# A change to a kernel

A Trainium2 kernel in Tile. Each change is traced through the code before it is run; then its result is given, and at the end why.

## The inputs

From the reference program:

~~~python
D_MODEL = 1024
BATCH = 1
SEQ = 512
DEPTH = 2
N_A_LAYERS = DEPTH // 2
N_B_LAYERS = DEPTH - N_A_LAYERS
CONV_WIDTH = 3
D_FF = 2816
N_HEADS = 8
QK_NOPE_DIM = 128
QK_ROPE_DIM = 64
V_HEAD_DIM = 128
Q_LORA_RANK = 512
KV_LORA_RANK = 256
ROPE_THETA = 10000.0
RMS_EPS = 1e-6
Q_BLOCK = 128
DEPTH_2 = 1
HEAD_DIM = 64
A_GROUPS = 4
A_WIDTH = A_GROUPS * HEAD_DIM
CHUNK = 128
B_HEADS = 6
B_WIDTH = B_HEADS * HEAD_DIM
DIL_PAIRS = ((128, 1), (512, 4), (2048, 16))
C_HEADS_PER_GROUP = 2
C_GROUPS = len(DIL_PAIRS)
C_HEADS = C_GROUPS * C_HEADS_PER_GROUP
C_WIDTH = C_HEADS * HEAD_DIM
C_DILATIONS = tuple(d for (w, d) in DIL_PAIRS for _ in range(C_HEADS_PER_GROUP))
N_OFFSETS = DIL_PAIRS[0][0] // DIL_PAIRS[0][1] + 1
MIX_WIDTH = A_WIDTH + B_WIDTH + C_WIDTH
IN_WIDTH = 2 * A_WIDTH + 3 * B_WIDTH + 3 * C_WIDTH
EPS = 1e-6
N_MOD = 6
_drawn_inputs = setup_inputs
def setup_inputs(seed=0):
    out = dict(first_inputs(seed))
    for name, value in second_inputs(seed + 1).items():
        if name != "x":
            out[name + "_2"] = value
    return out
def setup_inputs(seed=0):
    import zlib
    import numpy as np
    out = dict(_drawn_inputs(seed))
    spreads = {}
    factors = {'b_mix_norm': 8.0,
     'b_q_norm': 8.0,
     'kv_in_norm': 8.0,
     'kv_norm': 8.0,
     'ffn_norm': 2.939,
     'g_sgu_2': 5.374,
     'conv_b_2': 4.281,
     'b_sp_2': 2.811}
    for name, (base, spread) in spreads.items():
        noise = np.random.default_rng([zlib.crc32(name.encode()), seed]).standard_normal(out[name].shape)
        drawn = base * np.exp(spread * noise) if base else spread * noise
        out[name] = __import__('jax').numpy.asarray(drawn.astype(out[name].dtype))
    for name, factor in factors.items():
        out[name] = (out[name] * factor).astype(out[name].dtype)
    return out
~~~

## The kernel

This version passes the check below. Parts that the changes do not touch are left out, as marked.

~~~python
import math
from contextlib import ExitStack
import numpy as np
import concourse.bacc as bacc
import concourse.bass as bass
import concourse.tile as tile
from concourse import mybir
from concourse.bass_utils import run_bass_kernel_spmd
F32 = mybir.dt.float32
F32R = mybir.dt.float32r
I32 = mybir.dt.int32
AF = mybir.ActivationFunctionType
ALU = mybir.AluOpType
PSUM = bass.MemoryType.PSUM
P = 128
T = 512
D = 1024
KC = D // P
FF = 2816
FC = FF // P
HALF = FC // 2
SLAB = 2048
PIECE = 1408
# ... lines 24 to 37 left out
class Builder:
    def __init__(self, ctx, tc, dr, out):
        self.tc, self.nc, self.dr, self.out = tc, tc.nc, dr, out
        nc = self.nc
        self.ctx = ctx
        self.const = self.pool("const", 1)
        self.wraw = self.pool("wraw", 2)
        self.wsp = self.pool("wsp", 2)
        self.tmp = self.pool("tmp", 1)
        self.small = self.pool("small", 2)
        nc.scalar.preload_act_table(AF.Silu)
        self.par = self.const.tile([P, NPAR], F32, name="par")
        self.ident = self.const.tile([P, P], F32, name="ident")
# ... lines 51 to 56 stand in the diff
        nc.vector.memset(self.mhalf, -0.5)
        self.h = [self.const.tile([P, T], F32, name=f"h{c}") for c in range(KC)]
    def pool(self, name, bufs, ctx=None, **k):
        return (ctx or self.ctx).enter_context(
            self.tc.tile_pool(name=name, bufs=bufs, reuse_waits="tile", **k))
    def p(self, name, i, n=1):
        o = PARAMS[name] + i
        return self.par[:, o:o + n]
    def ps(self, tag="ps", bufs=None):
        return (self.stat if tag == "st" else self.psum).tile([P, T], F32, tag=tag, name=tag, bufs=bufs)
    def t(self, tag="t", bufs=None, pool=None, dt=F32, n=T):
        return (pool or self.ph).tile([P, n], dt, tag=tag, name=tag, bufs=bufs)
# ... lines 69 to 79 left out
    def split(self, src, pool, tag, scale=None, view=None, eng=None):
        nc = self.nc
        hi = pool.tile([P, T], F32R, tag=tag, name=tag + "h")
        lo = pool.tile([P, T], F32R, tag=tag, name=tag + "l")
        self.split_to(src, hi, lo, scale, view, eng)
        return hi, lo
    def split_to(self, src, hi, lo, scale=None, view=None, eng=None):
        nc = self.nc
        view = view or (lambda t: t)
        vh, vl = view(hi), view(lo)
        if eng is not None:
            eng.tensor_copy(vh, src)
        elif scale is None:
            nc.scalar.copy(vh, src)
        else:
            nc.scalar.activation(vh, src, AF.Identity, scale=scale)
        vf = view(hi.bitcast(F32))
        if scale is None:
            nc.vector.tensor_tensor(vl, src, vf, ALU.subtract)
        else:
            nc.vector.scalar_tensor_tensor(vl, src, scale, vf, ALU.mult, ALU.subtract)
    def slab(self, src, piece, pool=None):
        nc = self.nc
        n = src.shape[-1]
        raw = self.wraw.tile([P, SLAB], F32, tag="raw", name="raw")
        nc.sync.dma_start(raw[:, :n], src)
        for o in range(0, n, piece):
            hi = (pool or self.wsp).tile([P, piece if pool else PIECE], F32R, tag="whi", name="whi")
            lo = (pool or self.wsp).tile([P, piece if pool else PIECE], F32R, tag="wlo", name="wlo")
            m = min(piece, n - o)
# ... lines 110 to 116 stand in the diff
        mm(ps, wl, xh, start=False, stop=False)
        mm(ps, wh, xl, start=False, stop=last)
    def add3(self, ps, wh, wl, xh, xl, first=False):
        for a, b in ((wh, xh), (wl, xh), (wh, xl)):
            self.nc.tensor.matmul(ps, a, b, start=first, stop=True, skip_group_check=not first)
            first = False
    def gemm(self, w, xs, evac, slabs=None, group=1, m=0):
        kc = len(xs)
        for s in (slabs if slabs is not None else range(w.shape[0])):
            for hi, lo in self.slab(w[s], group * kc * P):
                for g in range(group):
                    ps = self.ps()
                    for k in range(kc):
                        o = (g * kc + k) * P
                        self.mm3(ps, hi[:, o:o + P], lo[:, o:o + P], *xs[k], k == 0, k == kc - 1)
                    evac(m, ps)
                    m += 1
    def gemm_first(self, w, xs, evac, n):
        ps = [self.ps() for _ in range(n)]
        for k, (xh, xl) in enumerate(xs):
            (hi, lo), = self.slab(w[k], n * P)
            for m in range(n):
                o = slice(m * P, m * P + P)
                self.mm3(ps[m], hi[:, o], lo[:, o], xh, xl, k == 0, k == KC - 1)
        for m in range(n):
# ... lines 142 to 169 stand in the diff
        with self.tc.issue_after(self.log_exp.ins):
            return self.nc.scalar.activation(*args, **kw)
    def sumsq(self, acc, s, first, scale=1.0):
        nc = self.nc
        if first:
            nc.scalar.activation(acc, s, AF.Square, scale=scale)
        else:
            sq = self.t("sq", 2, self.tmp)
            nc.scalar.activation(sq, s, AF.Square, scale=scale)
            nc.vector.tensor_tensor(acc, acc, sq, ALU.add)
    def token_sum(self, *accs):
        ps = self.ps("st", 1)
        for b in range(4):
            for i, acc in enumerate(accs):
                self.nc.tensor.matmul(ps[:, 2 * b:2 * b + 1], acc[:, b * P:(b + 1) * P], self.ones,
                                      start=i == 0, stop=i == len(accs) - 1)
# ... lines 186 to 192 stand in the diff
        ms = self.s4("ms")
        if by is None:
            nc.vector.tensor_scalar(ms, ss, 1.0 / dim, EPS, ALU.mult, ALU.add)
        else:
            nc.vector.scalar_tensor_tensor(ms, ss, 1.0 / dim, by, ALU.mult, ALU.mult)
            nc.vector.tensor_scalar(ms, ms, EPS, None, ALU.add)
        return self.rsqrt(ms)
    def rms_factor(self, srcs, dim):
        acc = self.t("acc", 1, self.tmp)
        for i, s in enumerate(srcs[:-1]):
            self.sumsq(acc, s, i == 0)
        last = self.t("sq", 2, self.tmp)
# ... lines 205 to 210 left out
    def bcast(self, r4, copy=True):
        nc = self.nc
        ps = self.ps("st", 1)
# ... lines 214 to 218 left out
        rb = self.t("rb", 2, self.tmp)
        nc.vector.tensor_copy(rb, ps)
        return rb
    def conv(self, x, w, i, n, bias=None):
        nc = self.nc
        y = self.t("cv", 3)
        if bias is None:
            nc.scalar.activation(y, x, AF.Identity, scale=self.p(w, 2 * n + i))
        else:
            nc.scalar.activation(y, x, AF.Identity, scale=self.p(w, 2 * n + i), bias=bias)
# ... lines 229 to 232 left out
    def add_h(self, m, ps, s=slice(0, T)):
        self.nc.vector.tensor_tensor(self.h[m][:, s], ps, self.h[m][:, s], ALU.add)
    def add_gated(self, gate):
        def add(m, ps, s=slice(0, T)):
            self.nc.vector.scalar_tensor_tensor(self.h[m][:, s], ps, self.mod[:, gate + m:gate + m + 1],
                                                self.h[m][:, s], ALU.mult, ALU.add)
# ... lines 239 to 245 stand in the diff
            add(m, ps, s)
            n = s.stop - s.start
            for i, (acc, scale) in enumerate(zip(self.accs, scales)):
                k = 1.0 if scale is None else self.p(scale, m)
                if m == 0:
                    nc.scalar.activation(acc[:, s], self.h[m][:, s], AF.Square, scale=k)
                    continue
                if m == KC - 1:
                    sq = self.t("last", 2, self.tmp, n=256)
                else:
                    sq = self.t("sq", 2, self.tmp)[:, :n]
                nc.scalar.activation(sq, self.h[m][:, s], AF.Square, scale=k)
                if m == KC - 1:
                    self.lasts[i, s.start // 256] = sq
                else:
# ... lines 261 to 269 stand in the diff
            self.nc.tensor.matmul(self.st[:, c], self.accs[i][:, t:t + P], self.ones, start=True, stop=False)
            self.nc.tensor.matmul(self.st[:, c], self.lasts[i, half][:, b * P:b * P + P], self.ones,
                                  start=False, stop=True)
# ... lines 273 to 281 stand in the diff
        self.half_bcast(half, self.rsqrt(ms, 2))
    def half_factors(self, half):
        nc = self.nc
        s1, s2 = self.half_sums(half), self.half_sums(half, 1)
        m1, ms, f = self.s4("m1", 2), self.s4("ms2", 2), self.s4("m2", 2)
# ... lines 287 to 294 stand in the diff
        nc = self.nc
        xs = []
        def chunks():
            for c in range(KC):
                start = self.tc.tile_snap_priority()
                nc.sync.dma_start(self.h[c], self.dr["xT"][c])
                xs.append(self.split(self.h[c], self.xs, "xs", self.p("a_mix", c)))
                yield xs[-1]
            nc.sync.dma_start(self.ident, self.dr["ident"])
            nc.sync.dma_start(self.par[:, 32:], self.dr["params"][:, 32:])
            with self.before(start):
                st["rb"] = self.bcast(self.rms_factor(self.h, D))
                st["r2"] = self.t("r2", 1)
                self.begun = nc.vector.tensor_tensor(st["r2"], st["rb"], st["rb"], ALU.mult)
        ys = []
        st = {}
        def evac(m, ps):
            if m % 3 == 0:
                st["t"] = self.t("si", 2)
                nc.vector.tensor_tensor(st["t"], ps, st["r2"], ALU.mult)
            elif m % 3 == 1:
                x = self.t("e", 2)
                nc.vector.tensor_tensor(x, ps, st["t"], ALU.mult)
                st["y"] = self.conv(x, "a_conv", m // 3, KC)
            else:
                b = self.t("si", 2)
                nc.vector.tensor_tensor(b, ps, st["rb"], ALU.mult)
                nc.vector.tensor_tensor(b, b, st["y"], ALU.mult)
                ys.append(self.split(b, self.hid, "hid"))
# ... lines 324 to 330 stand in the diff
            ys = []
            st = {}
            def evac(m, ps, half=half, ys=ys, st=st):
                j = half * HALF + m // 2
                ch = j + (m % 2) * FC
                if rb is not None:
                    e = self.t("e", 2)
                    nc.vector.tensor_tensor(e, ps, rb, ALU.mult)
                    y = self.conv(e, f"ffn_conv{i}", ch, 2 * FC)
                else:
                    y = self.conv(ps, f"ffn_conv{i}", ch, 2 * FC, self.p("convb2", ch))
                if m % 2 == 0:
                    st["s"] = self.t("si", 2)
                    nc.scalar.activation(st["s"], y, AF.Silu)
                else:
                    nc.vector.tensor_tensor(y, y, st["s"], ALU.mult)
                    ys.append(self.split(y, self.hid, "hid"))
                    if work is not None:
                        next(work, None)
                        if half and m < 4:
                            next(work, None)
            if first is None or half:
                self.gemm(up, xs, evac, range(half * HALF, half * HALF + HALF))
            else:
                xs = self.gemm_halves(first, xs, evac)
                self.gemm(up, xs, evac, range(2, HALF), m=4)
            o = half * KC
            if done is None or half == 0:
# ... lines 359 to 366 stand in the diff
        nc.sync.dma_start(ca, self.dr["c"].to_broadcast([P, D]))
        nc.scalar.activation(ca, ca, AF.Silu)
        for i in steps:
            w = self.ph.tile([P, D], F32, tag="ada", name="ada", bufs=2)
            nc.sync.dma_start(w, self.dr["w_ada"][i])
            with self.tc.issue_after(self.begun.ins):
                nc.vector.scalar_tensor_tensor(w, w, 1.0, ca, ALU.mult, ALU.mult, accum_out=self.mod[:, i:i + 1])
            yield
# ... lines 375 to 380 left out
        nc.vector.tensor_tensor(self.mgain[:, :8], self.p("final", 0, 8), self.p("g_mix", 0, 8), ALU.mult)
        nc.vector.tensor_tensor(self.mgain[:, :8], self.mgain[:, :8], self.mod[:, 8:16], ALU.mult)
        nc.vector.tensor_tensor(self.mgain[:, 8:], self.p("g_ffn", 0, 8), self.mod[:, 32:40], ALU.mult)
    def latent(self, w, r4, rr, g, dim, ctx, extra=None):
        nc = self.nc
        n = dim // P
        acc = self.t("acc", 1, self.tmp)
        cs = []
        def evac(m, ps):
# ... lines 390 to 392 left out
            nc.scalar.activation(c, ps, AF.Identity, scale=self.p(g, m))
            self.sumsq(acc, ps, m == 0)
            cs.append(c)
        self.gemm(self.dr[w], ctx, evac)
        f = self.factor(self.token_sum(acc), dim, rr)
        fb = self.bcast(self.mul4(f, r4, "f4"))
        res = []
        for c in cs:
            nc.vector.tensor_tensor(c, c, fb, ALU.mult)
            res.append(self.split(c, self.lat, "lat"))
        return res
    def swap(self, x):
        sw = self.t("rb", 2, self.tmp)
        for o in range(0, P, 64):
# ... lines 407 to 421 stand in the diff
            self.lat = self.pool("lat", 12, ctx, side="right")
            keep = self.pool("keep_b", 2, ctx, side="right")
            cons = self.pool("const_b", 1, ctx, side="right")
            cos, sin = self.load("cos1", cons), self.load("sin1", cons)
            mask = self.load("mask_b", cons)
            kr = []
            with ExitStack() as c1:
                self.xs = self.pool("xs_b", 16, c1)
                self.ph = self.pool("ph_b1", 1, c1)
# ... lines 431 to 434 left out
                r4 = self.rms_factor(self.h, D)
                rb = self.bcast(r4)
                rr = self.mul4(r4, r4, "rr")
                xq = self.norm_split("b_mix", xq_pool)
# ... lines 439 to 445 stand in the diff
            with ExitStack() as c2:
                v_pool = self.pool("v", 8, c2)
                k_pool, q_pool, r_pool = self.pool("k", 8, c2), self.pool("q", 8, c2), self.pool("r", 4, c2)
                self.ph = self.pool("ph_b2", 2, c2)
                o_pool = self.pool("o", 8, c2)
                self.psum = self.pool("psum_b2", 2, c2, space=PSUM)
                def project(pr):
                    (wh, wl), = self.slab(self.dr["w_ukv"][pr], 1024)
                    ks, vs, qs = [], [], []
                    for i in range(2):
                        ps = self.ps()
                        for k in range(2):
                            o = (2 * i + k) * P
                            self.mm3(ps, wh[:, o:o + P], wl[:, o:o + P], *ckv[k], k == 0, k == 1)
                        ks.append(self.split(ps, k_pool, "k"))
                    for b in range(4):
                        ps = self.ps()[:, :256]
                        for k in range(2):
                            o = 512 + 256 * k
                            ch, cl = (t[:, b * P:(b + 1) * P] for t in ckv[k])
                            self.mm3(ps, ch, cl, wh[:, o:o + 256], wl[:, o:o + 256], k == 0, k == 1)
                        v = v_pool.tile([P, T], F32R, tag="v", name="v")
                        self.split_to(ps, v[:, :256], v[:, 256:])
                        vs.append(v)
                    for i, (wh, wl) in enumerate(self.slab(self.dr["w_uq"][pr], 512)):
                        ps = self.ps()
                        for k in range(4):
                            o = k * P
                            self.mm3(ps, wh[:, o:o + P], wl[:, o:o + P], *cq[k], k == 0, k == 3)
# ... lines 475 to 481 stand in the diff
                ready = project(0)
                for pr in range(4):
                    ks, vs, qs, qr = ready
                    start = self.tc.tile_snap_priority()
                    if pr < 3:
                        ready = project(pr + 1)
                    outs = []
                    with self.before(start):
                        for i in range(2):
                            r = slice(64 * i, 64 * i + 64)
                            outs.append(self.attend(qs[i], (qr[0][r], qr[1][r]), ks[i], (krh[r], krl[r]),
                                                    [(v[:, i * P:(i + 1) * P], v[:, 256 + i * P:256 + (i + 1) * P])
                                                     for v in vs], mask, o_pool))
                    self.gemm(self.dr["w_o"], outs, self.add_h, (pr,), 4)
    def attend(self, q, qr, k, kr, vs, mask, o_pool):
        nc = self.nc
        scale = 192 ** -0.5
        regions = [(0, 0), (1, 0), (2, 0), (2, 256)]
        pts = [self.ps("pt", 3) for _ in range(3)]
        for b in range(4):
# ... lines 502 to 513 left out
            for j in range(b + 1):
                t, o = regions[j]
                o += (b - j) * P
                nc.tensor.transpose(pts[t][:, o:o + P], s[:, j * P:(j + 1) * P], self.ident)
        ph = [self.ph.tile([P, T], F32R, tag="pth", name="pth", bufs=5) for _ in range(3)]
        pl = [self.ph.tile([P, T], F32R, tag="ptl", name="ptl", bufs=5) for _ in range(3)]
        for i, n in enumerate((512, 384, 384)):
            self.split_to(pts[i][:, :n], ph[i][:, :n], pl[i][:, :n])
        out = self.ps("o", 1)
        for j in range(4):
            t, o = regions[j]
            n = T - j * P
# ... lines 526 to 544 stand in the diff
        for s in range(w.shape[0]):
            for hi, lo in self.slab(w[s], kp * n):
                for j in range(kp):
                    o = slice(j * n, j * n + n)
                    for b in range(4):
                        self.mm3(ps[b][:, :n], tok(xs[k][0], b), tok(xs[k][1], b), hi[:, o], lo[:, o],
                                 k == 0, k == KC - 1)
                    k += 1
        return ps
    def before(self, start):
        return self.tc.high_priority(offset=self.tc.tile_snap_priority() - start)
    def angles(self, pool):
        nc = self.nc
        pos = self.t("rb", 2, self.tmp, I32)
        nc.sync.dma_start(pos, self.dr["positions"].to_broadcast([P, T]))
        ang = self.t("sq", 2, self.tmp)
        nc.vector.tensor_copy(ang, pos)
        nc.vector.tensor_scalar(ang, ang, self.p("inv_freq", 0), None, ALU.mult)
        res = []
        for turn, name in ((0.25, "cos2"), (0.0, "sin2")):
            k, r = self.t("rb", 2, self.tmp), pool.tile([P, T], F32, name=name)
            nc.vector.tensor_scalar(k, ang, 0.5 / math.pi, turn, ALU.mult, ALU.add)
            nc.vector.tensor_scalar(k, k, MAGIC, None, ALU.add)
            nc.vector.tensor_scalar(k, k, MAGIC, None, ALU.subtract)
            nc.vector.scalar_tensor_tensor(r, k, -TWO_PI[0], ang, ALU.mult, ALU.add)
            for part in TWO_PI[1:]:
                nc.vector.scalar_tensor_tensor(r, k, -part, r, ALU.mult, ALU.add)
# ... lines 572 to 574 left out
            if turn:
                nc.scalar.activation(r, r, AF.Sin)
            else:
# ... lines 578 to 593 stand in the diff
        uv = self.ph.tile([P, 4 * T], F32, name="uv")
        ms = self.ph.tile([P, 16], F32, name="ms16")
        for b in range(4):
            o = slice(b * T, b * T + T)
            gelu = nc.scalar.activation(uv[:, o], ps[b], AF.Gelu_apprx_tanh)
            sq = self.t("gsq", 1, n=256)
            nc.scalar.activation(sq, uv[:, b * T + 256:b * T + T], AF.Square)
            nc.vector.tensor_reduce(ms[:, 4 * b:4 * b + 4], four(sq), mybir.AxisListType.X, ALU.add)
        with self.tc.issue_after(gelu.ins):
            self.log_exp = nc.scalar.preload_act_table_set("natural_log_exp_and_others")
        return uv, ms, whole
    def gating(self, uv, ms, y_pool):
        nc = self.nc
        ph = self.ph
        four = lambda t, n=64: t.rearrange("p (g c) -> p g c", c=n)
        wf = self.load("w_sp", ph)
# ... lines 610 to 626 left out
        mixed = [self.ps("sc", 3) for _ in range(2)]
        uv4 = uv.rearrange("p (b c) -> p b c", b=4)
        for g in range(4):
            ps = mixed[g // 2][:, 256 * (g % 2):256 * (g % 2) + 256].rearrange("p (b c) -> p b c", b=4)
            wg, vg = slice(g * P, g * P + P), slice(g * 64, g * 64 + 64)
            self.mm3(ps, w[0][:, wg], w[1][:, wg], vh[:, :, vg], vl[:, :, vg], True, True)
            nc.vector.scalar_tensor_tensor(y[:, :, vg], ps, self.p("b_sp", g), uv4[:, :, vg], ALU.add, ALU.mult)
        res = []
        for i in range(2):
            ps = self.ps("sc", 3)
            for b in range(4):
                nc.tensor.transpose(ps[:, b * P:(b + 1) * P], y[:, b, i * P:(i + 1) * P], self.ident)
            res.append(self.split(ps, y_pool, "y"))
# ... lines 640 to 648 stand in the diff
        view = lambda t: v(t)[:, :, 0::2, :]
        self.split_to(ps[:, :npair * P].rearrange("p (r s c) -> p r s c", s=2, c=64), hi, lo, view=view)
        return hi, lo
    def window(self, v, pair, h):
        o = 192 * pair + 64 * h
        return v[0][:, o:o + P], v[1][:, o:o + P]
    def pair(self, w, s, xs):
        res = []
        for hi, lo in self.slab(w[s], KC * P):
            ps = self.ps()
            for k in range(KC):
                o = k * P
# ... lines 661 to 673 stand in the diff
        (qh, ql), (kh, kl) = q, k
        zm, dn = self.ph.tile([P, 8], F32, name=f"zm{g}"), self.ph.tile([P, 8], F32, name=f"dn{g}")
        for h in range(2):
            rows = slice(64 * h, 64 * h + 64)
            p = self.t("pg" if g else "p0", 4 if g else 2, n=512 if g else 896)
            if g:
                banks = [[(b, b, b + 1) for b in range(4)]]
                masks = [self.maskd[g - 1].unsqueeze(1).to_broadcast([P, 4, P])]
# ... lines 682 to 685 left out
            for bank, mask in zip(banks, masks):
# ... lines 687 to 703 left out
    def dilated_values(self, vn, vp, y_pool):
# ... lines 705 to 712 left out
        def reorder(x, sel, keep):
# ... lines 714 to 721 left out
            res = pool.tile([P, 8], F32, name="reor", tag="reor", bufs=2)
# ... lines 723 to 750 left out
        ys = [None] * 3
        for g in (1, 2, 0):
            out = self.ps("st", 1)
# ... lines 754 to 790 left out
    def stick(self, q, k, rows, v, pair, h, out):
# ... lines 792 to 794 left out
        for t in (2, 1, 0):
# ... lines 796 to 826 left out
            wh = self.ph.tile([P, T], F32R, tag="wh", name="wh", bufs=3)
            wl = self.ph.tile([P, T], F32R, tag="wl", name="wl", bufs=3)
            self.split_to(w, wh[:, :n], wl[:, :n])
            for j in js:
                o, n = where[j][1], T - j * P
                vh, vl = self.window(v[j], pair, h)
                for i, (a, b) in enumerate(((vh, wh), (vl, wh), (vh, wl))):
                    nc.tensor.matmul(out[:, j * P:], a[:], b[:, o:o + n], start=h == 0 and j == 3 and i == 0,
                                     stop=True, skip_group_check=h > 0 or j < 3 or i > 0)
# ... lines 836 to 843 stand in the diff
                self.xs = self.pool("xs_c", 16, cx)
                self.psum = self.pool("psum_c", 4, cx, space=PSUM)
                ph = self.pool("ph_c1", 1, cx)
                cr = cx.enter_context(ExitStack())
                rot = self.pool("rot", 1, cr)
                with ExitStack() as ca:
                    self.ph = self.pool("ph_c0", 1, ca)
                    cos, sin = self.angles(rot)
# ... lines 852 to 855 left out
                        nc.scalar.copy(r, t)
                        return r
                    self.mask0, m4, self.mask_s = const("mask_0"), const("mask_4"), const("mask_s")
# ... lines 859 to 868 stand in the diff
                          for ps in self.gemm_tok(self.dr["w_vp"], xs, 256, 4, lambda t, b: t[:, b::4])]
                    with self.before(start):
                        y_a = self.gating(uv, ms, ya_pool)
# ... lines 872 to 894 stand in the diff
                for c in range(KC):
                    nc.vector.scalar_tensor_tensor(self.h[c], self.h[c], self.p("final", c), rb, ALU.mult,
                                                   ALU.mult)
            y_b = []
            with ExitStack() as ce:
                self.psum = self.pool("psum_e", 2, ce, space=PSUM)
                self.ph = self.pool("ph_c2", 1, ce)
                add = self.add_gated(16)
                for pr in range(3):
                    out = self.ps("o", 1)
                    for h in range(2):
                        self.stick(*bqk[pr], slice(64 * h, 64 * h + 64), vn, pr, h, out)
                        if h == 1 and pr == 2:
                            break
# ... lines 909 to 916 stand in the diff
        with ExitStack() as ctx:
            self.stat = self.pool("stat2", 1, ctx, space=PSUM)
            self.psum = self.pool("psum_f2", 7, ctx, space=PSUM)
            self.xs = self.pool("xs2", 16, ctx)
            wf = self.pool("w_f", 4, ctx)
            add = self.summed(self.add_gated(16))
            n = 3 * P
            w = self.dr["w_out_b"]
            (hi, lo), = self.slab(w[:, :2 * n], 2 * n)
            for m in range(2):
                ps = self.ps()
                for k in range(3):
# ... lines 929 to 946 stand in the diff
        s = self.half(half)
# ... lines 948 to 954 stand in the diff
        self.stat = self.pool(f"stat{i}", 1, ctx, space=PSUM)
# ... lines 956 to 963 stand in the diff
            rb = self.bcast(self.rms_factor(self.h, D))
            work = self.modulation(range(24 * i, 24 * i + 24))
# ... lines 966 to 973 stand in the diff
            self.ffn_phase(0, ctx)
        self.layer_b()
        stat = ExitStack()
# ... lines 977 to 984 left out
def layout(a):
# ... lines 986 to 1008 left out
    hi, lo = row[:, None], row[None]
    one = lambda m: np.where(m, 1, 0).astype(np.float32)
    neg = lambda m: np.where(m, 0, NEG).astype(np.float32)
    before = neg(lo >= hi)
# ... lines 1013 to 1019 left out
    pos = f["positions_2"]
# ... lines 1021 to 1047 left out
    def ffn(i, up, down):
        d[f"w_up{i}"] = pack(up[:, order], 2)
        d[f"w_down{i}"] = np.concatenate([pack(down[:HALF * P], 1), pack(down[HALF * P:], 1)])
# ... lines 1051 to 1064 left out
def kernel(**inputs):
    d = layout(inputs)
    nc = bacc.Bacc("TRN2", target_bir_lowering=False, num_devices=1)
    dr = {k: nc.dram_tensor(k, v.shape, mybir.dt.from_np(v.dtype), kind="ExternalInput").ap() for k, v in d.items()}
# ... lines 1069 to 1074 left out
~~~

## The check

Each version is built for the chip and then run in the instruction-level simulator with its race detector on. The run must end, and the outputs must be finite and agree with the reference within bounds. A version can fail by a data race, a semaphore race, a deadlock, NaN or inf, wrong values, a read of memory that it has not written, or a refusal by the build. The simulator fills memory that was never written with NaN and refuses most reads of bytes that still belong to an earlier tile. Tile gives a tile its slot at its first write; tiles of one tag take their slots in the order in which the code first writes them, while other ready work may be reordered; a deadlock over slots is found when the kernel is built.

## Change 1, to the kernel above

~~~diff
--- before.py
+++ after.py
@@ -51,6 +51,7 @@
         nc.sync.dma_start(self.par[:, :32], dr["params"][:, :32])
         self.mod = self.const.tile([P, 48], F32, name="mod")
         self.probs, self.zms, self.dns = [None] * 6, [None] * 3, [None] * 3
+        self.rbs = [None] * 2
         self.ones = self.const.tile([P, 1], F32, name="ones")
         nc.vector.memset(self.ones, 1.0)
         self.mhalf = self.const.tile([P, 16], F32, name="mhalf")
@@ -110,7 +111,10 @@
             s = slice(o, o + m)
             nc.scalar.copy(hi[:, :m], raw[:, s])
             nc.vector.tensor_tensor(lo[:, :m], raw[:, s], hi[:, :m].bitcast(F32), ALU.subtract)
-            yield hi, lo
+            if pool is None:
+                yield hi, lo
+            else:
+                yield hi, lo, m
     def mm3(self, ps, wh, wl, xh, xl, first, last):
         mm = self.nc.tensor.matmul
         mm(ps, wh, xh, start=first, stop=False)
@@ -142,28 +146,28 @@
             evac(m, ps[m])
     def half(self, half):
         return slice(256 * half, 256 * half + 256)
-    def gemm_halves(self, tiles, xs, evac):
+    def chunks(self, slabs):
+        return [(hi[:, o:o + P], lo[:, o:o + P]) for hi, lo, n in slabs for o in range(0, n, P)]
+    def gemm_halves(self, w, xs, evac):
         whole = []
-        ps = [self.ps() for _ in tiles]
+        ps = [self.ps() for _ in range(len(w) // KC)]
         for half in range(2):
             s = self.half(half)
             for k, (xh, xl) in enumerate(xs[half]):
                 if half == 0:
                     whole.append((xh, xl))
-                o = slice(k * P, k * P + P)
-                for p, (hi, lo) in zip(ps, tiles):
-                    self.mm3(p[:, s], hi[:, o], lo[:, o], xh[:, s], xl[:, s], k == 0, k == KC - 1)
+                for m, p in enumerate(ps):
+                    self.mm3(p[:, s], *w[m * KC + k], xh[:, s], xl[:, s], k == 0, k == KC - 1)
         for m, p in enumerate(ps):
             evac(m, p)
         return whole
-    def gemm_last(self, tiles, xs, evac, done):
+    def gemm_last(self, w, xs, evac, done):
         for half in range(2):
             s = self.half(half)
-            for m, hi, lo in tiles:
+            for m in w:
                 ps = self.ps()[:, :256]
                 for k, (xh, xl) in enumerate(xs):
-                    o = slice(k * P, k * P + P)
-                    self.mm3(ps, hi[:, o], lo[:, o], xh[:, s], xl[:, s], k == 0, k == len(xs) - 1)
+                    self.mm3(ps, *w[m][k], xh[:, s], xl[:, s], k == 0, k == len(xs) - 1)
                 evac(m, ps, s)
             done(half)
     def act(self, *args, **kw):
@@ -186,7 +190,7 @@
         return ps[:, 0:8:2]
     def rsqrt(self, ms, n=4):
         r = self.small.tile([P, n], F32, tag=f"r{n}", name="r", bufs=4)
-        self.nc.gpsimd.tensor_tensor(r, ms, self.mhalf[:, :n], ALU.pow)
+        self.powed = self.nc.gpsimd.tensor_tensor(r, ms, self.mhalf[:, :n], ALU.pow).ins
         return r
     def factor(self, ss, dim, by=None):
         nc = self.nc
@@ -239,7 +243,6 @@
         return add
     def summed(self, add, scales=(None,)):
         nc = self.nc
-        self.st = None
         self.accs = [self.t(tag, bufs, self.tmp) for _, tag, bufs in zip(scales, ("acc", "rb"), (1, 2))]
         self.lasts = {}
         def evac(m, ps, s=slice(0, T)):
@@ -261,9 +264,9 @@
                     nc.vector.tensor_tensor(acc[:, s], acc[:, s], sq, ALU.add)
         return evac
     def half_sums(self, half, i=0):
-        if self.st is None:
+        if i == 0:
             self.st = self.ps("st", 1)
-        o = 256 * half + 8 * i
+        o = 8 * i
         for b in range(2):
             c = slice(o + 2 * b, o + 2 * b + 1)
             t = 256 * half + b * P
@@ -273,9 +276,10 @@
         return self.st[:, o:o + 4:2]
     def half_bcast(self, half, r):
         for b in range(2):
-            o = 256 * half + b * P
-            self.nc.tensor.matmul(self.st[:, o:o + P], r[:, b:b + 1].to_broadcast([P, P]), self.ident,
+            self.nc.tensor.matmul(self.st[:, b * P:b * P + P], r[:, b:b + 1].to_broadcast([P, P]), self.ident,
                                   start=True, stop=True)
+        self.rbs[half] = self.t("rb", 2, self.tmp)[:, :256]
+        self.nc.vector.tensor_copy(self.rbs[half], self.st[:, :256])
     def half_factor(self, half):
         ms = self.s4("ms2", 2)
         self.nc.vector.tensor_scalar(ms, self.half_sums(half), 1.0 / D, EPS, ALU.mult, ALU.add)
@@ -287,8 +291,10 @@
         nc.vector.tensor_scalar(m1, s1, 1.0 / D, EPS, ALU.mult, ALU.add)
         nc.vector.tensor_scalar(f, m1, EPS, None, ALU.mult)
         nc.vector.scalar_tensor_tensor(ms, s2, 1.0 / D, f, ALU.mult, ALU.add)
-        self.half_bcast(half, self.rsqrt(ms, 2))
-        nc.gpsimd.tensor_tensor(self.r1[:, 2 * half:2 * half + 2], m1, self.mhalf[:, :2], ALU.pow)
+        r = self.rsqrt(ms, 2)
+        self.half_bcast(half, r)
+        with self.tc.issue_after(self.powed):
+            nc.gpsimd.tensor_tensor(self.r1[:, 2 * half:2 * half + 2], m1, self.mhalf[:, :2], ALU.pow)
     def norm_split(self, g, pool=None):
         return [self.split(self.h[c], pool or self.xs, "xs", self.p(g, c)) for c in range(KC)]
     def layer_a(self):
@@ -324,7 +330,7 @@
         self.gemm_first(self.dr["a_w_in_first"], chunks(), evac, 6)
         self.gemm(self.dr["a_w_in"], xs, evac, m=6)
         self.gemm(self.dr["a_w_out"], ys, self.add_h)
-    def ffn(self, i, xs, rb, add, work=None, done=None, first=None):
+    def ffn(self, i, xs, rb, add, work=None, done=None, first=None, late=None):
         nc = self.nc
         up, down = self.dr[f"w_up{i}"], self.dr[f"w_down{i}"]
         for half in range(2):
@@ -359,8 +365,8 @@
                 self.gemm(down, ys, add[half], range(o, o + KC))
             else:
                 self.gemm(down, ys, add[half], range(o, o + KC - 2))
-                self.gemm_last([(m, *next(self.slab(down[o + m], HALF * P))) for m in (KC - 2, KC - 1)], ys,
-                               add[half], done)
+                self.gemm_last({m: self.chunks(self.slab(down[o + m], late[1], late[0])) for m in (KC - 2, KC - 1)},
+                               ys, add[half], done)
     def modulation(self, steps):
         nc = self.nc
         ca = self.ph.tile([P, D], F32, name="cact")
@@ -407,15 +413,13 @@
             self.nc.scalar.dma_start(sw[o:o + 32], x[o + 32:o + 64])
             self.nc.scalar.dma_start(sw[o + 32:o + 64], x[o:o + 32])
         return sw
-    def rope(self, x, cos, sin, pool, tag, view=None):
+    def rope(self, x, cos, sin):
         nc = self.nc
         sw = self.swap(x)
         nc.vector.tensor_tensor(x, x, cos, ALU.mult)
         nc.vector.tensor_tensor(sw, sw, sin, ALU.mult)
         nc.vector.tensor_tensor(x, x, sw, ALU.add)
-        if view is None:
-            return self.split(x, pool, tag)
-        return self.split(view(x), pool, tag, view=lambda t: t.rearrange("p (c m) -> p c m", c=4))
+        return x
     def layer_b(self):
         nc = self.nc
         with ExitStack() as ctx:
@@ -439,7 +443,7 @@
                 def rope_k(ps):
                     x = self.t("kr", 1)
                     nc.vector.tensor_tensor(x, ps, rb, ALU.mult)
-                    kr.append(self.rope(x, cos, sin, keep, "kr"))
+                    kr.append(self.split(self.rope(x, cos, sin), keep, "kr"))
                 ckv = self.latent("w_dkv", r4, rr, "kv_norm", 256, xk, rope_k)
                 cq = self.latent("w_dq", r4, rr, "q_norm", 512, xq)
             krh, krl = kr[0]
@@ -475,7 +479,7 @@
                         if i == 0:
                             x = self.t("sq", 2, self.tmp)
                             nc.scalar.copy(x, ps)
-                            qr = self.rope(x, cos, sin, r_pool, "r")
+                            qr = self.split(self.rope(x, cos, sin), r_pool, "r")
                         else:
                             qs.append(self.split(ps, q_pool, "q"))
                     return ks, vs, qs, qr
@@ -526,19 +530,19 @@
             self.mm3(out[:, j * P:], *vs[j], ph[t][:, o:o + n], pl[t][:, o:o + n], j == 0, j == 3)
         return self.split(out, o_pool, "o")
     def norm_shift(self, gain, shift):
-        nc, st = self.nc, self.st
+        nc = self.nc
         xs = [[self.xs.tile([P, T], F32R, tag="xs", name=f"xs{i}") for i in "hl"] for _ in range(KC)]
-        def chunks(half):
+        def chunks(half, rb):
             for c in range(KC):
                 t = self.half(half)
                 v = self.t("sq", 2, self.tmp)[:, :256]
                 g, s = self.mgain[:, gain + c:gain + c + 1], self.mod[:, shift + c:shift + c + 1]
-                nc.vector.scalar_tensor_tensor(v, self.h[c][:, t], g, st[:, t], ALU.mult, ALU.mult)
+                nc.vector.scalar_tensor_tensor(v, self.h[c][:, t], g, rb, ALU.mult, ALU.mult)
                 hi, lo = xs[c]
                 nc.scalar.activation(hi[:, t], v, AF.Identity, bias=s)
                 nc.vector.scalar_tensor_tensor(lo[:, t], v, s, hi[:, t].bitcast(F32), ALU.add, ALU.subtract)
                 yield hi, lo
-        return [chunks(0), chunks(1)]
+        return [chunks(half, self.rbs[half]) for half in range(2)]
     def gemm_tok(self, w, xs, n, kp, tok):
         ps = [self.ps() for _ in range(4)]
         k = 0
@@ -578,16 +582,20 @@
                 nc.scalar.activation(r, r, AF.Sin, scale=self.p("sign", 0))
             res.append(r)
         return res
-    def gating_in(self, first, xs):
+    def gating_in(self, xs, pool):
         nc = self.nc
         four = lambda t: t.rearrange("p (g c) -> p g c", c=64)
         ps = [self.ps() for _ in range(4)]
-        whole = []
-        for half in range(2):
-            for k, x in enumerate(xs[half]):
+        w = (x for w in self.dr["w_a"] for x in self.slab(w, 2 * T, pool))
+        whole, ready = [], []
+        for half, j in ((0, 0), (0, 1), (0, 2), (1, 0), (0, 3), (1, 1), (1, 2), (1, 3)):
+            if half == 0:
+                ready.append(next(w))
+            for k in (2 * j, 2 * j + 1):
+                x = next(xs[half])
                 if half == 0:
                     whole.append(x)
-                hi, lo = (t[:, k % 2 * T:k % 2 * T + T] for t in first[k // 2])
+                hi, lo = (t[:, k % 2 * T:k % 2 * T + T] for t in ready[j][:2])
                 for b in (2 * half, 2 * half + 1):
                     t = slice(b * P, b * P + P)
                     self.mm3(ps[b], x[0][:, t], x[1][:, t], hi, lo, k == 0, k == KC - 1)
@@ -640,9 +648,8 @@
         return res
     def values(self, ps, npair, pool, tag):
         nc = self.nc
-        n = npair * 192
-        hi = pool.tile([P, max(n, T)], F32R, tag=tag + "h", name=tag + "h", bufs=4)[:, :n]
-        lo = pool.tile([P, max(n, T)], F32R, tag=tag + "l", name=tag + "l", bufs=4)[:, :n]
+        hi = pool.tile([P, npair * 192], F32R, tag=tag + "h", name=tag + "h", bufs=4)
+        lo = pool.tile([P, npair * 192], F32R, tag=tag + "l", name=tag + "l", bufs=4)
         v = lambda t: t.rearrange("p (r s c) -> p r s c", s=3, c=64)
         for t in (hi, lo):
             nc.gpsimd.memset(v(t)[:, :, 1:2, :].bitcast(F32), 0.0)
@@ -661,13 +668,19 @@
                 self.mm3(ps, hi[:, o:o + P], lo[:, o:o + P], *xs[k], k == 0, k == KC - 1)
             res.append(ps)
         return res
-    def dilated_qk(self, xs, cos, sin, g, pool):
-        view = lambda t: t.rearrange("p (m c) -> p c m", c=4)
+    def dilated_qk(self, xs, cos, sin, g):
+        hi, lo = self.wide("whi"), self.wide("wlo")
         res = []
-        for ps, scale in zip(self.pair(self.dr["w_cqk"], g, xs), (0.125, 1.0)):
+        for ps, scale, o in zip(self.pair(self.dr["w_cqk"], g, xs), (0.125, 1.0), (0, T)):
             x = self.t("sq", 2, self.tmp)
             self.nc.scalar.activation(x, ps, AF.Copy, scale=scale)
-            res.append(self.rope(x, cos, sin, pool, "qk", view if g else None))
+            x = self.rope(x, cos, sin)
+            res.append((hi[:, o:o + T], lo[:, o:o + T]))
+            if g:
+                self.split_to(x.rearrange("p (m c) -> p c m", c=4), *res[-1],
+                              view=lambda t: t.rearrange("p (c m) -> p c m", c=4))
+            else:
+                self.split_to(x, *res[-1])
         return res
     def dilated_scores(self, g, q, k):
         nc = self.nc
@@ -836,8 +849,10 @@
     def mixer(self, stat):
         nc = self.nc
         held = ExitStack()
-        vp_pool = self.pool("vp", 4, held, side="right")
+        wq = self.pool("wq", 3, held, side="right")
+        self.wide = lambda tag: wq.tile([P, D], F32R, tag=tag, name=tag + "q")
         with ExitStack() as ctx:
+            vp_pool = self.pool("vp", 4, ctx, side="right")
             cons = self.pool("const_c", 1, ctx, side="right")
             ya_pool = self.pool("y_a", 4, ctx, side="right")
             with stat as cx:
@@ -859,10 +874,7 @@
                     self.maskd = (self.mask0[:, :P], m4)
                     self.negtri, self.negone, self.identr = const("negtri"), const("negone"), const("ident")
                     self.keep_to, self.keep_from = self.load("keep_to", cons), self.load("keep_from", cons)
-                    with ExitStack() as cw:
-                        wa = self.pool("w_a", 4, cw)
-                        first = [x for w in self.dr["w_a"] for x in self.slab(w, 1024, wa)]
-                        uv, ms, xs = self.gating_in(first, self.norm_shift(0, 0))
+                    uv, ms, xs = self.gating_in(self.norm_shift(0, 0), wq)
                     self.ph = self.pool("ph_g", 1, ca)
                     start = self.tc.tile_snap_priority()
                     vp = [self.values(ps, 2, vp_pool, "vp")
@@ -872,23 +884,24 @@
                 vn_pool = self.pool("vn", 4, ctx, side="right")
                 yc_pool = self.pool("y_c", 6, ctx, side="right")
                 self.ph = ph
-                with cr as cq:
-                    qk_c = self.pool("qk_c", 8, cq)
-                    qk = self.dilated_qk(xs, cos, sin, 1, qk_c)
+                with cr:
+                    qk = self.dilated_qk(xs, cos, sin, 1)
                     for g, after in ((1, 2), (2, 0), (0, None)):
                         mine, start = qk, self.tc.tile_snap_priority()
                         if after is not None:
-                            qk = self.dilated_qk(xs, cos, sin, after, qk_c)
+                            qk = self.dilated_qk(xs, cos, sin, after)
                         else:
                             vn = [self.values(ps, 4, vn_pool, "vn") for ps in
                                   self.gemm_tok(self.dr["w_vn"], xs, T, 2, lambda t, b: t[:, b * P:(b + 1) * P])]
                         with self.before(start):
                             self.dilated_scores(g, *mine)
-                qk_pool = self.pool("qk_b", 12, ctx, side="right")
                 bqk = []
                 for pr in range(3):
-                    q, k = self.pair(self.dr["w_bqk"], pr, xs)
-                    bqk.append((self.split(q, qk_pool, "qk", 0.125), self.split(k, qk_pool, "qk")))
+                    hi, lo = self.wide("whi"), self.wide("wlo")
+                    parts = [(hi[:, o:o + T], lo[:, o:o + T]) for o in (0, T)]
+                    for ps, part, scale in zip(self.pair(self.dr["w_bqk"], pr, xs), parts, (0.125, None)):
+                        self.split_to(ps, *part, scale)
+                    bqk.append(parts)
                 with self.before(start):
                     y_c = self.dilated_values(vn, vp, yc_pool)
                 rb = self.bcast(self.r1)
@@ -909,8 +922,7 @@
                         n = 2 * (2 * pr + h)
                         if n < KC:
                             self.gemm(self.dr["w_out_ac"], y_a + y_c, add, (n // 2,), m=n)
-                    y_b.append((vp_pool.tile([P, T], F32R, tag="vph", name="ybh"),
-                                vp_pool.tile([P, T], F32R, tag="vpl", name="ybl")))
+                    y_b.append([self.wide(tag)[:, :T] for tag in ("whi", "wlo")])
                     self.split_to(out, *y_b[-1])
         self.last_phase(y_b, held)
     def last_phase(self, y_b, held):
@@ -929,18 +941,20 @@
                     o = slice(m * n + k * P, m * n + k * P + P)
                     self.mm3(ps, hi[:, o], lo[:, o], *y_b[k], k == 0, k == 2)
                 add(m, ps)
-            tiles = []
+            late = {}
             for m in (2, 5):
                 (hi, lo), = self.slab(w[:, m * n:m * n + 3 * n], 3 * n)
-                tiles += [(m + i, hi[:, i * n:i * n + n], lo[:, i * n:i * n + n]) for i in range(3)]
-            self.gemm_last(tiles, y_b, add, self.half_factor)
-            first = [x for w in self.dr["w_up2"][:2] for x in self.slab(w, D, wf)]
+                for i in range(3):
+                    late[m + i] = self.chunks([(hi[:, i * n:i * n + n], lo[:, i * n:i * n + n], n)])
+            self.gemm_last(late, y_b, add, self.half_factor)
+            first = [x for w in self.dr["w_up2"][:2] for x in self.chunks(self.slab(w, D, wf))]
             held.close()
             self.hid = self.pool("hid2", 28, ctx, side="right")
             self.ph = self.pool("ph_f2", 1, ctx)
             xs = self.norm_shift(8, 24)
             add = self.add_gated(40)
-            self.ffn(2, xs, None, (add, self.summed(add)), done=self.final_norm, first=first)
+            self.ffn(2, xs, None, (add, self.summed(add)), done=self.final_norm, first=first,
+                     late=(wf, D))
     def final_norm(self, half):
         nc = self.nc
         self.half_factor(half)
@@ -948,7 +962,7 @@
         for c in range(0, KC, 2):
             o = self.ph.tile([P, 2, 256], F32, tag="fo", name="fo", bufs=3)
             for i in range(2):
-                nc.vector.scalar_tensor_tensor(o[:, i], self.h[c + i][:, s], self.p("g_final", c + i), self.st[:, s],
+                nc.vector.scalar_tensor_tensor(o[:, i], self.h[c + i][:, s], self.p("g_final", c + i), self.rbs[half],
                                                ALU.mult, ALU.mult)
             nc.sync.dma_start(self.out[c:c + 2, :, s].rearrange("c p t -> p c t"), o)
     def ffn_phase(self, i, ctx):
@@ -956,8 +970,8 @@
         with ExitStack() as ctx:
             self.xs = self.pool(f"xs{i}", 16, ctx)
             self.psum = self.pool(f"psum_f{i}", 7, ctx, space=PSUM)
-            self.ph = self.pool(f"ph_f{i}", 1, ctx)
-            self.hid = self.pool(f"hid{i}", 28, ctx, side="right")
+            self.hid = self.pool(f"hid{i}", 28 - i, ctx)
+            self.ph = self.pool(f"ph_f{i}", 1, ctx, side="right")
             if i == 0:
                 self.layer_a()
             xs = self.norm_split(f"ffn_norm{i}")
@@ -966,8 +980,10 @@
             if i == 0:
                 self.ffn(i, xs, rb, (self.add_h, self.add_h), work)
             else:
+                late = self.pool("late1", 4, ctx)
                 self.r1 = self.const.tile([P, 4], F32, name="r1")
-                self.ffn(i, xs, rb, (self.add_h, self.summed(self.add_h, (None, "final"))), work, self.half_factors)
+                self.ffn(i, xs, rb, (self.add_h, self.summed(self.add_h, (None, "final"))), work, self.half_factors,
+                         late=(late, 6 * P))
                 self.modulation_end()
     def build(self):
         with ExitStack() as ctx:
~~~

### Trace

1. The hunks in order.
 - Builder: adds `self.rbs`, a Python list.
 - `slab`: yields a third item `m` when a pool is given.
 - `chunks`, `gemm_halves`, `gemm_last`: weights become lists of 128-column pairs.
 - `rsqrt`: stores `self.powed`.
 - `summed`, `half_sums`: a fresh `st` PSUM tile for each half, columns `8*i + 2*b`.
 - `half_bcast`: writes `st[:, 0:256]`, then copies it to a tile of tag `rb` in `tmp`, bufs 2.
 - `half_factors`: the r1 pow is placed after the rsqrt pow on GpSimd.
 - `ffn`: new `late` argument.
 - `rope`: returns x unsplit; callers split it.
 - `norm_shift`: reads `self.rbs[half]` instead of `st`.
 - `gating_in`: weights stream through `wq`, in an interleaved order.
 - `values`: exact widths. `dilated_qk`, `bqk`, `y_b`: `wide` tiles in `wq`.
 - `mixer`: `wq` has 3 bufs; `vp_pool` moves to `ctx`.
 - `last_phase`, `final_norm`, `ffn_phase`: `late` dict, `rbs`, hid1 of 27, `late1` of 4.

2. `slab` arity. Calls with a pool are in `gating_in` (`ready[j][:2]`), in `first` and in the late weights (both through `chunks`, which unpacks `hi, lo, n`). Calls without one, such as `(hi, lo), = self.slab(...)`, still receive pairs. In `last_phase` the list handed to `chunks` carries its own third item `n` = 384. Every unpacking matches.

3. Late weights. For i=1, n = 11*128 = 1408 and the piece is 768: 768 and 640, giving 6+5 = 11 chunks for 11 `ys`. Two values of m give four tiles per tag in `late1`, bufs 4. For layer 2 the piece is 1024: 8+3 = 11 chunks, again four tiles in `wf`. `first` takes two slabs of 2048, four tiles, 32 chunks; `len(w) // KC` = 4 accumulators out of 7. The four `wf` slots come free after `gemm_halves`, well before the late slabs.

4. `wq` in `gating_in`. Four pieces go through 3 slots. The order is (0,0),(0,1),(0,2),(1,0),(0,3),(1,1),(1,2),(1,3). Piece 0 has its last use in (1,0), which precedes the load of piece 3 at (0,3). Piece 3 therefore finds slot 0 released by work written earlier.

5. `wq` later. `dilated_qk` takes one pair for g=1, 2 and 0, each released after its scores. `bqk` takes three pairs. `y_b[0]` is written after the second `stick` of pair 0, the last reader of `bqk[0]`; likewise for pairs 1 and 2. Slots 0, 1 and 2 cycle with no reader behind a blocked writer.

6. `st` and the accumulate bits. For half 0, sums land in columns 0, 2 and, with i=1, in 8, 10. Each column is a start matmul followed at once by its accumulating one, so a later start clears only finished columns' bits; the Trainium skill's PSUM page says such a clear touches bits and not data. `half_bcast` overwrites columns 0 to 255. Its operand r depends on `ms`, which depends on `s2` and, through `f` and `m1`, on `s1`. Both reads precede the overwrite. Half 1 needs a new `st` in the single buffer; half 0's tile ends with `tensor_copy(self.rbs[half], self.st[:, :256])`. That copy also makes the bank free.

7. The GpSimd pow: `issue_after(self.powed)` only queues the r1 pow behind r's; `m1` is an SBUF tile. No cycle arises.

8. `rb` slots during the second half of `ffn` 1. Tag `rb` in `tmp` has 2 slots. The norm factor `rb = self.bcast(...)` is last read by the up projections. `accs[1]` is an `rb` tile, first written at m == 0 of the second down projection. `rbs[0]` takes the slot of the norm factor. `rbs[1]` is first written after `half_sums(1, 1)` has read `accs[1]` for the last time, so it takes that slot. At the end of `ffn` 1 the two slots hold `rbs[0]` and `rbs[1]`, and both are still to be read.

9. Who takes `rb` next, in code order, and who reads `rbs`? In `mixer`, `cos, sin = self.angles(rot)` stands before `self.gating_in(self.norm_shift(0, 0), wq)`. Inside `angles`: `pos = self.t("rb", 2, self.tmp, I32)`, then the DMA into `pos`. `pos` is the third `rb` tile and needs `rbs[0]` or `rbs[1]` to be released. Earlier the factors stayed in the PSUM tile `self.st`, so both `rb` slots were free here.

10. Can the readers of `rbs[0]` run ahead of `pos`? They are `nc.vector.scalar_tensor_tensor(v, self.h[c][:, t], g, rb, ...)`, with `v = self.t("sq", 2, self.tmp)[:, :256]`. Their first writes are to tiles of tag `sq`. `angles` also has `ang = self.t("sq", 2, self.tmp)`, first written by `nc.vector.tensor_copy(ang, pos)`, and written in the code before any v. Tiles of one tag are first written in code order, so no v can be written until `ang` is; `ang` reads `pos`; `pos` waits for an `rb` slot; that slot is released only when all eight v of a half have been computed. The chain closes: `pos` → release of `rbs` → v → `ang` → `pos`.

11. Could one of the two `rbs` be released otherwise? `rbs[0]` is read only by `chunks(0)` and `rbs[1]` only by `chunks(1)`; both generators are advanced inside `gating_in`, after `angles`. The two k tiles in `angles` also use `rb`, so they sit behind `pos`. Raising priority does not change the order within a tag. The unseen lines around the call cannot remove a printed reader.

12. Layer 2 for comparison: after `half_factor`, `norm_shift(8, 24)` reads `rbs` with no `angles` between, and `final_norm` reads `rbs[half]` directly. Those uses close. The cycle exists only in `mixer`.

13. Ranking. The slices, `wq` rotation, PSUM columns and operand types show no fault, and each `rbs` tile is written before its first read. The slot cycle on `rb` and `sq` in `mixer` does not depend on timing and stands at build time, before any simulation. The forecast is a deadlock over slots found by the build.

Verdict before the run: it deadlocks (chance of passing: 14 in 100).

### Result

The version deadlocked.

~~~text
DeadlockException: Deadlock detected!
Tile whi_8975 (needed by I-8977, InstTensorCopy from kernel.py::112) is waiting for a slot of tag 'whi' (without tag= or offset=, a tile's tag is its name) of pool 'wq' (bufs=3); all of that tag's slots are held by whi_8881, whi_8905, whi_8931.
Tile raw_9381 (needed by I-9382, InstDMACopy from kernel.py::106) is waiting for a slot of tag 'raw' (without tag= or offset=, a tile's tag is its name) of pool 'wraw' (bufs=2); all of that tag's slots are held by raw_8929, raw_9295.
Tile whi_9297 (needed by I-9299, InstTensorCopy from kernel.py::112) is waiting for a slot of tag 'whi' (without tag= or offset=, a tile's tag is its name) of pool 'wsp' (bufs=2); all of that tag's slots are held by whi_9087, whi_9139.
Tile acc_10081 (needed by I-10082, InstTensorCopy from kernel.py::757) is waiting for a slot of tag 'acc' (without tag= or offset=, a tile's tag is its name) of pool 'tmp' (bufs=1); all of that tag's slots are held by acc_10051.
Tile rb_8802 (needed by I-8803, InstDMACopy from kernel.py::563) is waiting for a slot of tag 'rb' (without tag= or offset=, a tile's tag is its name) of pool 'tmp' (bufs=2); all of that tag's slots are held by rb_8656, rb_8758.
If the tiles on a line above must be live at the same time, raise bufs= for their tag or give some of them another tag.
  line 1086, in kernel: with tile.TileContext(nc, schedule_with_timeline_sim=True) as tc, ExitStack() as ctx:
~~~

## Trying a fix

Steps 9 and 10 found this: `rb_8802` is `pos`, filled by the DMA at line 563, and its holders `rb_8656` and `rb_8758` are `rbs[0]` and `rbs[1]`. Two 256-column factors fit one 512-column `rb` tile, so sharing it leaves `angles` a slot.

~~~diff
--- before.py
+++ after.py
@@ -279,5 +279,7 @@
             self.nc.tensor.matmul(self.st[:, b * P:b * P + P], r[:, b:b + 1].to_broadcast([P, P]), self.ident,
                                   start=True, stop=True)
-        self.rbs[half] = self.t("rb", 2, self.tmp)[:, :256]
+        if half == 0:
+            self.rb_halves = self.t("rb", 2, self.tmp)
+        self.rbs[half] = self.rb_halves[:, self.half(half)]
         self.nc.vector.tensor_copy(self.rbs[half], self.st[:, :256])
     def half_factor(self, half):
~~~

Half 0 takes the slot of the finished norm factor and half 1 fills the same tile's other columns. The slot of `accs[1]` then comes free after its last sum, so `pos` and the two `k` tiles can pass through it in turn, `ang` is written and the `v` tiles follow. No space is added. The other waits look like consequences; left-out users of `rb` and the space of the rearranged pools remain risks. Chance of passing: 79 in 100.

The patched version passed the check.

It was not run on a chip. The pass bears out that a single `rb` tile for both halves breaks the cycle, and no second fault appeared. The patch cures the fault and keeps the factors in SBUF, as the change intended. It gives up separate release of the two halves: neither's bytes come free before the other's last reader. With the factors unread, `pos` and both `k` tiles share one slot.

## Why change 1 failed

The rule that decides the case is given with the check: tiles of one tag are first written in the order in which the code writes them. So `ang` has to be written before any `v`, however ready `v` is. The message prints no line for `sq`; that link comes from the code and this rule. Before the change `norm_shift` read the factors from `st` in PSUM, so `angles` found `rb` slots that held no unread factor.

On a chip. The build stops while the instructions are being ordered, so no program exists and nothing reaches a chip.

The trace in hindsight. Steps 8 to 11 decided it, and they hold: two unread factors fill `rb`, and `ang` stands before every `v` on `sq`. The message confirms the `rb` half directly. The recount of step 3 holds too: 768 + 640 = 1408 columns give 6 + 5 = 11 chunks, 1024 + 384 give 8 + 3, and 32 chunks make 4 accumulators.

Step 4's four pieces through three `wq` slots look alarming beside the message's first line. The order there frees piece 0 before piece 3, and the patched version leaves that rotation unchanged and passes. The trace named no second fault, and its deciding steps did not rest on left-out lines.

To carry over. When a value comes to be held in a tile of a shared tag, list every later first write of that tag up to the value's last reader, and find those that need the value's slot. Then check whether a reader of the value waits for one of them, through data or through the order of first writes within another tag.
